# A change to a kernel

A Trainium2 kernel in Tile. Each change is traced through the code before it is run; then its result is given, and at the end why.

## The inputs

From the reference program:

~~~python
D_MODEL = 1024
BATCH = 1
SEQ = 2048
DEPTH = 1
D_MIX = D_MODEL
D_REC = D_MIX // 2
D_ATT = D_MIX - D_REC
N_LRU_BLOCKS = 8
LRU_BLOCK = D_REC // N_LRU_BLOCKS
LRU_C = 8.0
CONV_WIDTH = 4
HEAD_DIM = 64
N_HEADS = D_ATT // HEAD_DIM
DILATED_PATTERNS = ((128, 1), (512, 4), (2048, 16))
ROPE_THETA = 10000.0
NORM_EPS = 1e-6
NEG_INF = -1e30
D_IN_PROJ = 2 * D_REC + 4 * D_ATT
SPLIT_IDX = (D_REC, 2 * D_REC, 2 * D_REC + D_ATT, 2 * D_REC + 2 * D_ATT, 2 * D_REC + 3 * D_ATT)
kernel_name = 'hymba_rglru_dilated_attn_layer'
_drawn_inputs = setup_inputs
def setup_inputs(seed: int = 0) -> dict:
    key = jax.random.key(seed)
    ks = jax.random.split(key, 20)
    D = D_MODEL
    nrm = lambda k, shape, fan_in: jax.random.normal(k, shape, jnp.float32) * fan_in ** -0.5
    x = jax.random.normal(ks[0], (BATCH, SEQ, D), jnp.float32)
    c = jax.random.normal(ks[1], (BATCH, D), jnp.float32)
    offsets = jax.random.randint(ks[2], (BATCH, 1), 0, 4096, dtype=jnp.int32)
    positions = offsets + jnp.arange(SEQ, dtype=jnp.int32)[None, :]
    w_ada = nrm(ks[3], (DEPTH, D, 3 * D), D) * 0.5
    b_ada = 0.02 * jax.random.normal(ks[4], (DEPTH, 3 * D), jnp.float32)
    norm_pre = 1.0 + 0.1 * jax.random.normal(ks[5], (DEPTH, D), jnp.float32)
    norm_post = 1.0 + 0.1 * jax.random.normal(ks[6], (DEPTH, D), jnp.float32)
    w_in = nrm(ks[7], (DEPTH, D, D_IN_PROJ), D)
    conv_w = nrm(ks[8], (DEPTH, CONV_WIDTH, D_REC), CONV_WIDTH)
    conv_b = 0.02 * jax.random.normal(ks[9], (DEPTH, D_REC), jnp.float32)
    w_rg_a = nrm(ks[10], (DEPTH, N_LRU_BLOCKS, LRU_BLOCK, LRU_BLOCK), LRU_BLOCK)
    b_rg_a = 0.02 * jax.random.normal(ks[11], (DEPTH, D_REC), jnp.float32)
    w_rg_x = nrm(ks[12], (DEPTH, N_LRU_BLOCKS, LRU_BLOCK, LRU_BLOCK), LRU_BLOCK)
    b_rg_x = 0.02 * jax.random.normal(ks[13], (DEPTH, D_REC), jnp.float32)
    a_c = jax.random.uniform(ks[14], (DEPTH, D_REC), jnp.float32, 0.9, 0.999)
    a_base = a_c ** (1.0 / LRU_C)
    lru_lambda = jnp.log(a_base) - jnp.log1p(-a_base)
    norm_rec = 1.0 + 0.1 * jax.random.normal(ks[15], (DEPTH, D_REC), jnp.float32)
    norm_att = 1.0 + 0.1 * jax.random.normal(ks[16], (DEPTH, D_ATT), jnp.float32)
    w_out = nrm(ks[17], (DEPTH, D_MIX, D), D_MIX)
    return {'x': x, 'c': c, 'positions': positions, 'w_ada': w_ada, 'b_ada': b_ada,
            'norm_pre': norm_pre, 'norm_post': norm_post, 'w_in': w_in, 'conv_w': conv_w,
            'conv_b': conv_b, 'w_rg_a': w_rg_a, 'b_rg_a': b_rg_a, 'w_rg_x': w_rg_x,
            'b_rg_x': b_rg_x, 'lru_lambda': lru_lambda, 'norm_rec': norm_rec,
            'norm_att': norm_att, 'w_out': w_out}
def setup_inputs(seed=0):
    import zlib
    import numpy as np
    out = dict(_drawn_inputs(seed))
    spreads = {}
    factors = {'conv_b': 4.177,
     'b_rg_a': 52.13,
     'b_rg_x': 24.328,
     'norm_rec': 10.729,
     'norm_att': 4.854,
     'w_rg_a': 2.7}
    for name, (base, spread) in spreads.items():
        noise = np.random.default_rng([zlib.crc32(name.encode()), seed]).standard_normal(out[name].shape)
        drawn = base * np.exp(spread * noise) if base else spread * noise
        out[name] = __import__('jax').numpy.asarray(drawn.astype(out[name].dtype))
    for name, factor in factors.items():
        out[name] = (out[name] * factor).astype(out[name].dtype)
    return out
~~~

## The kernel

This version passes the check below. Parts that the changes do not touch are left out, as marked.

~~~python
import math
from contextlib import ExitStack
import concourse.bass as bass
import concourse.tile as tile
from concourse import mybir
F32 = mybir.dt.float32
F32R = mybir.dt.float32r
I32 = mybir.dt.int32
AF = mybir.ActivationFunctionType
ALU = mybir.AluOpType
AX = mybir.AxisListType
PSUM = bass.MemoryType.PSUM
DRAM = bass.MemoryType.DRAM
P = 128
T = 2048
D = 1024
KC = D // P
DR = 512
E_IN = 3072
NH = 8
CH = 512
# ... lines 22 to 24 left out
OXA, OGA, OQ, OK_, OV, OGB = 0, 512, 1024, 1536, 2048, 2560
VW = 65
# ... lines 27 to 29 left out
TWO_PI_2 = round((2.0 * math.pi - TWO_PI_1) / _q) * _q
TWO_PI_3 = 2.0 * math.pi - TWO_PI_1 - TWO_PI_2
INV_TWO_PI = 1.0 / (2.0 * math.pi)
MAGIC = 12582912.0
class Layer:
    def __init__(self, tc, io):
# ... lines 36 to 41 stand in the diff
        nc.sync.dma_start(self.ident, io["ident"])
        rows = ld.tile([80, P], F32, name="rows")
        r = 0
        spans = {}
        for name, n in (("c", 8), ("b_ada", 24), ("norm_pre", 8), ("conv_w", 16), ("conv_b", 4),
                        ("b_rg_a", 4), ("b_rg_x", 4), ("lru_lambda", 4), ("norm_rec", 4), ("norm_att", 4)):
            src = io[name]
            src = src.rearrange("a (k p) -> (a k) p", p=P) if len(src.shape) == 2 else \
# ... lines 50 to 52 left out
            r += n
        cp = ps.tile([P, 512], F32, name="cp", tag="mm")
        nc.tensor.transpose(cp[:, 0:80], rows, self.ident[0:80, 0:80])
        self.cols = pool.tile([P, 80], F32, name="cols")
        nc.vector.tensor_copy(self.cols, cp[:, 0:80])
# ... lines 58 to 69 stand in the diff
        nc.vector.memset(self.tiny, 2.0 ** -114)
        self.halfpi = pool.tile([P, 1], F32, name="halfpi")
        nc.vector.memset(self.halfpi, math.pi / 2)
        self.silu_c = pool.tile([P, KC], F32, name="silu_c")
        nc.scalar.activation(self.silu_c, self.col["c"], AF.Sigmoid)
        nc.vector.tensor_mul(self.silu_c, self.silu_c, self.col["c"])
        self.G = pool.tile([P, KC], F32, name="G")
        self.S = pool.tile([P, KC], F32, name="S")
        self.GP = pool.tile([P, D], F32, name="GP")
        self.ss_rec = pool.tile([P, T // P], F32, name="ss_rec")
        self.negc8 = pool.tile([P, 4], F32, name="negc8")
        self.c8 = pool.tile([P, 4], F32, name="c8")
    def softplus(self, ld):
        nc = self.nc
        lam = self.col["lru_lambda"]
        v = nc.vector
        az = ld.tile([P, 4], F32, name="az")
        v.tensor_scalar(az, lam, -1.0, None, ALU.mult)
        v.tensor_tensor(az, az, lam, ALU.max)
        y = ld.tile([P, 4], F32, name="spy")
        nc.scalar.activation(y, az, AF.Exp, scale=-1.0)
        d = ld.tile([P, 4], F32, name="spd")
        v.tensor_scalar(d, y, 2.0, None, ALU.add)
        v.reciprocal(d, d)
        s = ld.tile([P, 4], F32, name="sps")
        v.tensor_mul(s, y, d)
        s2 = ld.tile([P, 4], F32, name="sps2")
        v.tensor_mul(s2, s, s)
        acc = ld.tile([P, 4], F32, name="spacc")
        v.tensor_scalar(acc, s2, 1.0 / 17.0, 1.0 / 15.0, ALU.mult, ALU.add)
        for n in (13, 11, 9, 7, 5, 3, 1):
            v.tensor_mul(acc, acc, s2)
            v.tensor_scalar(acc, acc, 1.0 / n, None, ALU.add)
        v.tensor_mul(acc, acc, s)
        v.tensor_scalar(acc, acc, 2.0, None, ALU.mult)
        z = ld.tile([P, 4], F32, name="spz")
        v.tensor_scalar(z, lam, -1.0, 0.0, ALU.mult, ALU.max)
        v.tensor_add(acc, acc, z)
        v.tensor_scalar(self.c8, acc, LRU_C, None, ALU.mult)
        v.tensor_scalar(self.negc8, acc, -LRU_C, None, ALU.mult)
    def gate_weights(self, pool, ld):
# ... lines 111 to 117 stand in the diff
                    st[64 * two:64 * two + 64, :, 64 * two:64 * two + 64],
                    io[nm].rearrange("a (j two) p q -> two p (a j) q", two=2)[two])
            hi = pool.tile([P, 4, P], F32R, name=nm + "_h")
            lo = pool.tile([P, 4, P], F32R, name=nm + "_l")
# ... lines 122 to 153 stand in the diff
        nc.vector.memset(ones, 1.0)
        nc.sync.dma_start(self.GP, self.io["norm_post"].to_broadcast([P, D]))
        for half in range(2):
            gp = ps.tile([P, 512], F32, name="gp", tag="mm")
            for k in range(4):
                dg = ld.tile([P, P], F32, name="dg")
                nc.vector.tensor_scalar(dg, self.ident, g[:, 4 * half + k:4 * half + k + 1], None, ALU.mult)
                nc.tensor.matmul(gp[:, k * P:(k + 1) * P], lhsT=ones, rhs=dg, start=True, stop=True)
            sl = slice(half * 512, half * 512 + 512)
            nc.vector.tensor_tensor(self.GP[:, sl], gp, self.GP[:, sl], ALU.mult)
# ... lines 164 to 183 stand in the diff
        v.tensor_mul(cos, s, s)
# ... lines 185 to 197 stand in the diff
            nc.sync.dma_start(x, self.io["x"][0][r0:r0 + P, :])
            for n in range(2):
                sq = xp.tile([P, CH], F32, name="sq", tag="sq", bufs=1)
                nc.scalar.activation(sq, x[:, n * CH:(n + 1) * CH], AF.Square, accum_out=ss2[:, t, n:n + 1])
            xs.append(x)
        nc.vector.tensor_reduce(ss, ss2, AX.X, ALU.add)
        nc.scalar.activation(ss, ss, AF.Sqrt, scale=1.0 / D, bias=self.eps)
# ... lines 205 to 210 stand in the diff
                nc.tensor.transpose(pt[:, t * P:(t + 1) * P], xs[t][:, k * P:(k + 1) * P], self.ident)
            g, s = self.G[:, k:k + 1], self.S[:, k:k + 1]
            nc.scalar.activation(hh[:, k, :], pt, AF.Identity, scale=g, bias=s)
            hf = xp.tile([P, CH], F32, name="hf", tag="hf", bufs=2)
# ... lines 215 to 228 stand in the diff
                oh, ol = wh[:, kk, :], wl[:, kk, :]
                if rotary:
# ... lines 231 to 240 stand in the diff
        (wh, wl), (hh, hl) = w, h
        o = ps.tile([P, CH], F32, name=name, tag="mm")
        sl = slice(s * P, (s + 1) * P)
        for k in range(KC):
            nc.tensor.matmul(o, lhsT=wh[:, k, sl], rhs=hh[:, k, :], start=k == 0, stop=False)
            nc.tensor.matmul(o, lhsT=wh[:, k, sl], rhs=hl[:, k, :], start=False, stop=False)
            nc.tensor.matmul(o, lhsT=wl[:, k, sl], rhs=hh[:, k, :], start=False, stop=k == KC - 1)
        return o
    def tmajor(self, ps, w, h, t, name):
        nc = self.nc
        (wh, wl), (hh, hl) = w, h
        o = ps.tile([P, CH], F32, name=name, tag="mm")
        sl = slice(t * P, (t + 1) * P)
        for k in range(KC):
            nc.tensor.matmul(o[:, 0:256], lhsT=hh[:, k, sl], rhs=wh[:, k, :], start=k == 0, stop=False)
# ... lines 256 to 380 stand in the diff
        for s in range(2):
            nc.sync.dma_start(kl[64 * s:64 * s + 64, :].bitcast(F32),
                              self.qk_s["k"][2 * pr + s, 1].rearrange("two c t -> (two c) t"))
        outs = [op.tile([P, 16, 2, 66], F32, name=f"o{p}") for p in range(3)]
        vts = []
        for s in range(2):
# ... lines 387 to 389 left out
            for half in range(2):
                rows = slice(64 * half, 64 * half + 64)
                nc.sync.dma_start(qs[rows, :].bitcast(F32), self.qk_s["q"][h, half ^ s].rearrange("two c t -> (two c) t"))
                nc.sync.dma_start(kh[rows, :].bitcast(F32), self.qk_s["k"][h, 0].rearrange("two c t -> (two c) t"))
            hi = slice(64 * s, 64 * s + 64)
            for p in range(3):
# ... lines 396 to 410 left out
                elif p == 1:
                    units = [(4 * n + r, slice(512 * n + r, 512 * n + 512, 4),
                              slice(512 * max(n - 1, 0) + r, 512 * n + 512, 4), 4 * max(n - 1, 0) + r, 4 * n + r)
                             for n in range(4) for r in range(4)]
                else:
                    units = [(r, slice(r, T, 16), slice(r, T, 16), r, r) for r in range(16)]
                for g in self.groups(units):
# ... lines 418 to 427 stand in the diff
                self.transposed(wk, ps, todo[i - lag1])
            if 0 <= i - lag2:
                ctx = todo[i - lag2]
                if "args" in ctx:
                    self.values(wk, ps, ctx)
                else:
                    self.store_pair(ctx["pair"], ctx["outs"])
    def store_pair(self, pr, outs):
        nc = self.nc
        for p in range(3):
            src = outs[p]
            dst = self.o_s[p][:, 2 * pr:2 * pr + 2, :]
# ... lines 440 to 459 left out
        g, qs, kh, kl, hi, vt, out, s = ctx["args"]
        sp = ps.tile([P, 512], F32, name="sp", tag="s")
        for (b, qsl, ksl, bp, bc), o, n in g:
# ... lines 463 to 491 left out
        g, qs, kh, kl, hi, vt, out, s = ctx["args"]
        pT = ctx["pT"]
        pv = ps.tile([P, 4, 66], F32, name="pvo", tag="pv")
        for k, ((b, qsl, ksl, bp, bc), o, n) in enumerate(g):
# ... lines 496 to 514 left out
        nc.scalar.activation(out, ss, AF.Sqrt, scale=1.0 / n, bias=self.eps)
        nc.vector.reciprocal(out, out)
    def final_tile(self, ld, wk, ps, b, out):
        nc = self.nc
        v = nc.vector
        r0 = b * P
        rows = slice(r0, r0 + P)
# ... lines 522 to 524 left out
        gb = ld.tile([P, DR], F32, name="gbt")
        nc.sync.dma_start(gb, self.gb_s[rows, :])
        ya = ld.tile([P, 2, 4, P], F32R, name="yat")
        for kind in range(2):
            nc.sync.dma_start(ya[:, kind].bitcast(F32), self.y_s[kind, :, rows].rearrange("(j p) t -> p j t", p=P))
        x = ld.tile([P, D], F32, name="xt")
        nc.sync.dma_start(x, self.io["x"][0][rows, :])
        ra = wk.tile([P, 1], F32, name="ra")
# ... lines 533 to 566 left out
        sq = wk.tile([P, D], F32, name="fsq")
        nc.scalar.activation(sq[:, 0:DR], y, AF.Square, accum_out=ssb)
        self.rsqrt_mean(ssb, ssb, DR)
        py = ps.tile([P, 512], F32, name="pyT", tag="tr")
        for j in range(4):
            nc.tensor.transpose(py[:, j * P:(j + 1) * P], y[:, j * P:(j + 1) * P], self.ident)
        yh = wk.tile([P, 4, P], F32R, name="ybh")
        yl = wk.tile([P, 4, P], F32R, name="ybl")
        nc.scalar.copy(yh.rearrange("p j t -> p (j t)"), py)
        v.tensor_tensor(yl.rearrange("p j t -> p (j t)"), py, yh.rearrange("p j t -> p (j t)").bitcast(F32), ALU.subtract)
        for n in range(2):
            pb = ps.tile([P, 512], F32, name="pmixb", tag="mm")
            sl = slice(n * 512, n * 512 + 512)
# ... lines 580 to 582 left out
                nc.tensor.matmul(pb, lhsT=yl[:, j], rhs=self.wo_h[:, 4 + j, sl], start=False, stop=j == 3)
            v.scalar_tensor_tensor(mixa[:, sl], pb, ssb, mixa[:, sl], ALU.mult, ALU.add)
        ssm = wk.tile([P, 1], F32, name="ssm")
        nc.scalar.activation(sq, mixa, AF.Square, accum_out=ssm)
        self.rsqrt_mean(ssm, ssm, D)
# ... lines 588 to 600 stand in the diff
            self.y_s = dr.tile([2, DR, T], F32R, name="y_s").bitcast(F32)
            self.o_s = [dr.tile([T, NH, 66], F32, name=f"o_s{p}") for p in range(3)]
            halo = const.tile([P, 4, 3], F32, name="halo")
# ... lines 604 to 664 stand in the diff
        self.last = pools[-1][0]
        self.i = 0
    def tile(self, shape, dt, name, tag):
        if tag == "mm":
            pool = self.turn[self.i % len(self.turn)]
            self.i += 1
            return pool.tile(shape, dt, name=name, tag=tag, bufs=sum(p is pool for p in self.turn))
        return self.last.tile(shape, dt, name=name, tag=tag, bufs=2)
_INS = ["x", "c", "positions", "w_ada", "b_ada", "norm_pre", "norm_post", "w_in", "conv_w", "conv_b",
        "w_rg_a", "b_rg_a", "w_rg_x", "b_rg_x", "lru_lambda", "norm_rec", "norm_att", "w_out"]
def _constants():
    import numpy as np
    ident = np.eye(P, dtype=np.float32)
# ... lines 678 to 684 stand in the diff
def kernel(**inputs):
    import numpy as np
    import concourse.bacc as bacc
    from concourse.bass_utils import run_bass_kernel_spmd
    nc = bacc.Bacc("TRN2", target_bir_lowering=False, num_devices=1)
    arrays, io = {}, {}
    named = {n: np.ascontiguousarray(inputs[n]) for n in _INS}
    named.update(_constants())
    for name, a in named.items():
        arrays[f"in_{name}"] = a
        io[name] = nc.dram_tensor(f"in_{name}", a.shape, mybir.dt.from_np(a.dtype), kind="ExternalInput").ap()
# ... lines 696 to 700 left out
~~~

## The check

Each version is built for the chip and then run in the instruction-level simulator with its race detector on. The run must end, and the outputs must be finite and agree with the reference within bounds. A version can fail by a data race, a semaphore race, a deadlock, NaN or inf, wrong values, a read of memory that it has not written, or a refusal by the build. The simulator fills memory that was never written with NaN and refuses most reads of bytes that still belong to an earlier tile. Tile gives a tile its slot at its first write; tiles of one tag take their slots in the order in which the code first writes them, while other ready work may be reordered; a deadlock over slots is found when the kernel is built. The race detector takes semaphore waits and drains, with what follows from them, as order. Queue order serves between TensorE's matmuls and transposes, except in the row-tile case below; on another engine it does not order a compute instruction's write after an earlier compute instruction's read, whatever the distance. It also counts as data races, when nothing orders them, two engines on one PSUM bank and 32-partition quadrant, reads included; two matmuls from different row tiles of one tiling mode into one bank and quadrant; and two Pool instructions in which different Q7 cores both read or both write the same 16 partitions, the cores being counted from each operand's start partition. A wait on an engine's compute instruction covers its earlier compute instructions. Most reads of SBUF or PSUM bytes last written under another tensor's name are refused, padding included.

## Change 1, to the kernel above

~~~diff
--- before.py
+++ after.py
@@ -36,6 +36,16 @@
         self.tc = tc
         self.nc = tc.nc
         self.io = io
+        self.now = 0
+        self.later = []
+    def defer(self, steps, fn):
+        self.later.append((self.now + steps, fn))
+    def tick(self, n=1):
+        self.now += n
+        due = [f for t, f in self.later if t <= self.now]
+        self.later = [(t, f) for t, f in self.later if t > self.now]
+        for f in due:
+            f()
     def constants(self, pool, ld, ps):
         nc, io = self.nc, self.io
         self.ident = pool.tile([P, P], F32, name="ident")
@@ -58,12 +68,10 @@
         self.col = {k: self.cols[:, a:a + n] for k, (a, n) in spans.items()}
         self.freq = pool.tile([P, 1], F32, name="freq")
         nc.sync.dma_start(self.freq, io["freq"])
-        self.mask = pool.tile([P, 512], F32, name="mask")
+        self.mask = pool.tile([P, 256], F32, name="mask")
         nc.sync.dma_start(self.mask, io["mask"])
-        self.onez = pool.tile([P, 8], F32, name="onez")
-        for h in range(4):
-            nc.vector.memset(self.onez[:, 2 * h:2 * h + 1], 1.0)
-            nc.vector.memset(self.onez[:, 2 * h + 1:2 * h + 2], 0.0)
+        self.ones = pool.tile([P, 1], F32, name="ones")
+        nc.vector.memset(self.ones, 1.0)
         self.eps = pool.tile([P, 1], F32, name="eps")
         nc.vector.memset(self.eps, EPS)
         self.tiny = pool.tile([P, 1], F32, name="tiny")
@@ -111,7 +119,7 @@
         nc, io = self.nc, self.io
         self.gw = {}
         for nm in ("w_rg_a", "w_rg_x"):
-            st = ld.tile([P, 4, P], F32, name=nm + "_st", tag="gst")
+            st = ld.tile([P, 4, P], F32, name=nm + "_st", tag="xc")
             nc.vector.memset(st, 0.0)
             for two in range(2):
                 nc.sync.dma_start(
@@ -122,32 +130,47 @@
             nc.vector.tensor_copy(hi, st)
             nc.vector.tensor_tensor(lo, st, hi.bitcast(F32), ALU.subtract)
             self.gw[nm] = (hi, lo)
-    def ada_cols(self, wada, ps, part, tag):
-        nc = self.nc
-        acc = ps.tile([P, 512], F32, name=f"ada{part}", tag=tag)
-        for e4 in range(4):
-            w = wada.tile([P, KC, 256], F32, name="wada", tag="wh" if e4 % 2 else "wl")
-            nc.sync.dma_start(
-                w, self.io["w_ada"][0][:, part * D + e4 * 256:part * D + (e4 + 1) * 256].rearrange(
+    def ada_scale_shift(self, hp, tags, ps, ld):
+        nc = self.nc
+        ba = self.col["b_ada"]
+        acc = [ps.tile([P, 512], F32, name=f"ada{n}", tag="mm") for n in range(2)]
+        sc = ld.tile([P, KC], F32, name="sc")
+        for e in range(2):
+            for part in (1, 0):
+                w = hp.tile([P, KC, 512], F32, name="wada", tag=tags[part])
+                col = part * D + e * 512
+                for k4 in range(2):
+                    nc.sync.dma_start(
+                        w[:, 4 * k4:4 * k4 + 4], self.io["w_ada"][0][k4 * 512:(k4 + 1) * 512, col:col + 512].rearrange(
+                            "(k p) e -> p k e", p=P))
+                for s in range(4):
+                    j = 4 * e + s
+                    for k in range(KC):
+                        nc.tensor.matmul(acc[part][:, j:j + 1], lhsT=w[:, k, s * P:(s + 1) * P],
+                                         rhs=self.silu_c[:, k:k + 1], start=k == 0, stop=k == KC - 1)
+                sl = slice(4 * e, 4 * e + 4)
+                if part:
+                    nc.vector.tensor_add(sc[:, sl], acc[1][:, sl], ba[:, KC + 4 * e:KC + 4 * e + 4])
+                    nc.vector.scalar_tensor_tensor(self.G[:, sl], sc[:, sl], 1.0, self.col["norm_pre"][:, sl],
+                                                   ALU.add, ALU.mult)
+                else:
+                    nc.vector.tensor_add(self.S[:, sl], acc[0][:, sl], ba[:, sl])
+    def ada_gate(self, wp, ps, ld):
+        nc = self.nc
+        a = ps.tile([P, 512], F32, name="ada2", tag="mm")
+        for e in range(4):
+            w = []
+            for k4 in range(2):
+                st = wp.tile([P, 4, 256], F32, name="wst", bufs=self.wst_bufs)
+                col = 2 * D + e * 256
+                nc.sync.dma_start(st, self.io["w_ada"][0][k4 * 512:(k4 + 1) * 512, col:col + 256].rearrange(
                     "(k p) e -> p k e", p=P))
+                w.append(st)
             for s in range(2):
-                j = 2 * e4 + s
+                j = 2 * e + s
                 for k in range(KC):
-                    nc.tensor.matmul(acc[:, j:j + 1], lhsT=w[:, k, s * P:(s + 1) * P],
+                    nc.tensor.matmul(a[:, j:j + 1], lhsT=w[k // 4][:, k % 4, s * P:(s + 1) * P],
                                      rhs=self.silu_c[:, k:k + 1], start=k == 0, stop=k == KC - 1)
-        return acc
-    def ada_scale_shift(self, wada, ps, ld):
-        nc = self.nc
-        ba = self.col["b_ada"]
-        a = self.ada_cols(wada, ps, 1, "mm")
-        sc = ld.tile([P, KC], F32, name="sc")
-        nc.vector.tensor_add(sc, a[:, 0:KC], ba[:, KC:2 * KC])
-        nc.vector.scalar_tensor_tensor(self.G, sc, 1.0, self.col["norm_pre"], ALU.add, ALU.mult)
-        b = self.ada_cols(wada, ps, 0, "mm")
-        nc.vector.tensor_add(self.S, b[:, 0:KC], ba[:, 0:KC])
-    def ada_gate(self, wada, ps, ld):
-        nc = self.nc
-        a = self.ada_cols(wada, ps, 2, "mm")
         g = ld.tile([P, KC], F32, name="gcol")
         nc.vector.tensor_add(g, a[:, 0:KC], self.col["b_ada"][:, 2 * KC:3 * KC])
         ones = ld.tile([P, P], F32, name="onesq")
@@ -164,20 +187,20 @@
     def trig(self, pool, wk, c):
         nc = self.nc
         v = nc.vector
-        pi = wk.tile([P, CH], I32, name="pos_i", tag="tr0")
+        pi = wk.tile([P, CH], I32, name="pos_i", tag="ac")
         nc.sync.dma_start(pi, self.io["positions"][:, c * CH:(c + 1) * CH].to_broadcast([P, CH]))
-        a = wk.tile([P, CH], F32, name="ang", tag="tr1")
+        a = wk.tile([P, CH], F32, name="ang", tag="bs")
         v.tensor_copy(a, pi)
         v.tensor_scalar(a, a, self.freq, None, ALU.mult)
-        n = wk.tile([P, CH], F32, name="turns", tag="tr2")
+        n = wk.tile([P, CH], F32, name="turns", tag="as_")
         v.tensor_scalar(n, a, INV_TWO_PI, MAGIC, ALU.mult, ALU.add)
         v.tensor_scalar(n, n, MAGIC, None, ALU.subtract)
         for part in (TWO_PI_1, TWO_PI_2, TWO_PI_3):
             v.scalar_tensor_tensor(a, n, -part, a, ALU.mult, ALU.add)
-        s = wk.tile([P, CH], F32, name="sin_h", tag="tr2")
+        s = wk.tile([P, CH], F32, name="sin_h", tag="as_")
         nc.scalar.activation(s, a, AF.Sin, scale=0.5)
         nc.scalar.activation(a, a, AF.Abs)
-        ch = wk.tile([P, CH], F32, name="cos_h", tag="tr3")
+        ch = wk.tile([P, CH], F32, name="cos_h", tag="bc")
         nc.scalar.activation(ch, a, AF.Sin, scale=-0.5, bias=self.halfpi)
         cos = pool.tile([P, CH], F32, name=f"cos{c}", tag="cos", bufs=2)
         sin = pool.tile([P, CH], F32, name=f"sin{c}", tag="sin", bufs=2)
@@ -185,13 +208,11 @@
         v.tensor_scalar(cos, cos, -2.0, 1.0, ALU.mult, ALU.add)
         v.scalar_tensor_tensor(sin, s, 2.0, ch, ALU.mult, ALU.mult)
         return cos, sin
-    def prep(self, hpool, tag, xp, sm, ps, c):
-        nc = self.nc
-        hh = hpool.tile([P, KC, CH], F32R, name=f"hh{c}", tag=tag + "h")
-        hl = hpool.tile([P, KC, CH], F32R, name=f"hl{c}", tag=tag + "l")
+    def prep_x(self, xp, c):
+        nc = self.nc
         xs = []
-        ss2 = sm.tile([P, 4, 2], F32, name="ss2")
-        ss = sm.tile([P, 4], F32, name="ss")
+        ss2 = xp.tile([P, 4, 2], F32, name="ss2", tag="ss2", bufs=1)
+        ss = xp.tile([P, 4], F32, name="ss", tag="ss", bufs=1)
         for t in range(4):
             x = xp.tile([P, D], F32, name="x", tag="x")
             r0 = c * CH + t * P
@@ -205,6 +226,11 @@
         nc.vector.reciprocal(ss, ss)
         for t in range(4):
             nc.vector.tensor_scalar(xs[t], xs[t], ss[:, t:t + 1], None, ALU.mult)
+        return xs
+    def prep_h(self, hpool, tag, xp, ps, xs, c):
+        nc = self.nc
+        hh = hpool.tile([P, KC, CH], F32R, name=f"hh{c}", tag=tag + "h")
+        hl = hpool.tile([P, KC, CH], F32R, name=f"hl{c}", tag=tag + "l")
         for k in range(KC):
             pt = ps.tile([P, CH], F32, name="xT", tag="tr")
             for t in range(4):
@@ -215,14 +241,17 @@
             nc.vector.tensor_scalar(hf, pt, g, s, ALU.mult, ALU.add)
             nc.gpsimd.tensor_tensor(hl[:, k, :], hf, hh[:, k, :].bitcast(F32), ALU.subtract)
         return hh, hl
-    def weights(self, wp, col, rotary=False, src=None, scale=None):
+    def weights(self, wp, wst, col, rotary=False, col2=None):
         nc = self.nc
         wh = wp.tile([P, KC, 256], F32R, name="wh")
         wl = wp.tile([P, KC, 256], F32R, name="wl")
         for k4 in range(2):
-            st = wp.tile([P, 4, 256], F32, name="wst", bufs=self.wst_bufs)
+            st = wst.tile([P, 4, 256], F32, name="wst", bufs=self.wst_bufs)
             rows = slice(k4 * 512, (k4 + 1) * 512)
-            nc.sync.dma_start(st, (src or self.io["w_in"])[0][rows, col:col + 256].rearrange("(k p) e -> p k e", p=P))
+            n = 256 if col2 is None else P
+            for o, cc in ((0, col), (P, col2)) if col2 is not None else ((0, col),):
+                nc.sync.dma_start(st[:, :, o:o + n],
+                                  self.io["w_in"][0][rows, cc:cc + n].rearrange("(k p) e -> p k e", p=P))
             for k in range(4):
                 kk = 4 * k4 + k
                 i = st[:, k, :]
@@ -231,10 +260,9 @@
                     i = i.rearrange("p (h two c) -> p two h c", two=2, c=32)
                     oh = oh.rearrange("p (two h c) -> p two h c", two=2, c=32)
                     ol = ol.rearrange("p (two h c) -> p two h c", two=2, c=32)
-                if scale is not None:
-                    nc.vector.tensor_scalar(st[:, k, :], st[:, k, :], scale(kk), None, ALU.mult)
                 nc.vector.tensor_copy(oh, i)
-                nc.gpsimd.tensor_tensor(ol, i, oh.bitcast(F32), ALU.subtract)
+                eng = nc.vector if kk % 3 == 2 else nc.gpsimd
+                eng.tensor_tensor(ol, i, oh.bitcast(F32), ALU.subtract)
         return wh, wl
     def fmajor(self, ps, w, h, s, name):
         nc = self.nc
@@ -256,125 +284,140 @@
             nc.tensor.matmul(o[:, 0:256], lhsT=hh[:, k, sl], rhs=wl[:, k, :], start=False, stop=False)
             nc.tensor.matmul(o[:, 0:256], lhsT=hl[:, k, sl], rhs=wh[:, k, :], start=False, stop=k == KC - 1)
         return o
-    def qk_group(self, wp, rw, ps, hs, which, quad, chunks):
-        nc = self.nc
-        w = self.weights(wp, (OQ if which == "q" else OK_) + 256 * quad, rotary=True)
-        for c in chunks:
-            cos, sin = self.cs[c]
-            a = self.fmajor(ps, w, hs[c], 0, "pa")
-            b = self.fmajor(ps, w, hs[c], 1, "pb")
-            ac = rw.tile([P, CH], F32, name="ac")
-            bs = rw.tile([P, CH], F32, name="bs")
-            as_ = rw.tile([P, CH], F32, name="as_")
-            bc = rw.tile([P, CH], F32, name="bc")
-            nc.vector.tensor_tensor(ac, a, cos, ALU.mult)
-            nc.vector.tensor_tensor(as_, a, sin, ALU.mult)
-            nc.vector.tensor_tensor(bs, b, sin, ALU.mult)
-            nc.vector.tensor_tensor(bc, b, cos, ALU.mult)
-            nc.gpsimd.tensor_tensor(ac, ac, bs, ALU.subtract)
-            nc.vector.tensor_tensor(bc, bc, as_, ALU.add)
-            for part, f in ((0, ac), (1, bc)):
-                hi = rw.tile([P, CH], F32R, name="rhi")
-                lo = rw.tile([P, CH], F32R, name="rlo")
-                nc.scalar.copy(hi, f)
-                nc.gpsimd.tensor_tensor(lo, f, hi.bitcast(F32), ALU.subtract)
-                for kind, tl in ((0, hi), (1, lo)):
-                    nc.sync.dma_start(
-                        self.qk_s[which][4 * quad:4 * quad + 4, kind, part, :, c * CH:(c + 1) * CH],
-                        tl.bitcast(F32))
-    def v_group(self, wp, rw, ps, hs, quad, chunks):
-        nc = self.nc
-        w = self.weights(wp, OV + 256 * quad)
-        for c in chunks:
-            for t in range(4):
-                o = self.tmajor(ps, w, hs[c], t, "pv")
-                ov = o[:, 0:256].rearrange("p (h d) -> p h d", d=64)
-                vr = rw.tile([P, 4, VW], F32, name="vr")
-                nc.scalar.copy(vr[:, :, 0:64], ov)
-                nc.vector.memset(vr[:, :, 64:65], 1.0)
-                r0 = c * CH + t * P
-                nc.sync.dma_start(self.v_s[r0:r0 + P, 4 * quad:4 * quad + 4, :], vr)
-    def gb_group(self, wp, rw, ps, hs, half, chunks):
-        nc = self.nc
-        w = self.weights(wp, OGB + 256 * half)
-        for c in chunks:
-            for t in range(4):
-                o = self.tmajor(ps, w, hs[c], t, "pgb")
-                sg = rw.tile([P, 256], F32, name="sgb")
-                nc.scalar.activation(sg, o[:, 0:256], AF.Sigmoid)
-                nc.vector.tensor_tensor(sg, sg, o[:, 0:256], ALU.mult)
-                r0 = c * CH + t * P
-                nc.sync.dma_start(self.gb_s[r0:r0 + P, 256 * half:256 * half + 256], sg)
-    def rec_group(self, wp, rw, ps, hs, pair, chunks, gtag, stag):
-        nc = self.nc
-        v = nc.vector
-        w = self.weights(wp, OXA + 256 * pair)
-        wg = self.weights(wp, OGA + 256 * pair)
+    def qk(self, rw, ps, h, w, which, quad, c):
+        nc = self.nc
+        cos, sin = self.cs[c]
+        ac = rw.tile([P, CH], F32, name="ac")
+        bs = rw.tile([P, CH], F32, name="bs")
+        as_ = rw.tile([P, CH], F32, name="as_")
+        bc = rw.tile([P, CH], F32, name="bc")
+        a = self.fmajor(ps, w, h, 0, "pa")
+        nc.vector.tensor_tensor(ac, a, cos, ALU.mult)
+        nc.vector.tensor_tensor(as_, a, sin, ALU.mult)
+        self.tick()
+        b = self.fmajor(ps, w, h, 1, "pb")
+        nc.vector.tensor_tensor(bs, b, sin, ALU.mult)
+        nc.vector.tensor_tensor(bc, b, cos, ALU.mult)
+        nc.gpsimd.tensor_tensor(ac, ac, bs, ALU.subtract)
+        nc.vector.tensor_tensor(bc, bc, as_, ALU.add)
+        for part, f in ((0, ac), (1, bc)):
+            hi = rw.tile([P, CH], F32R, name="rhi")
+            lo = rw.tile([P, CH], F32R, name="rlo")
+            nc.scalar.copy(hi, f)
+            eng = nc.gpsimd if part else nc.vector
+            eng.tensor_tensor(lo, f, hi.bitcast(F32), ALU.subtract)
+            for kind, tl in ((0, hi), (1, lo)):
+                nc.sync.dma_start(
+                    self.qk_s[which][4 * quad:4 * quad + 4, kind, part, :, c * CH:(c + 1) * CH], tl.bitcast(F32))
+        self.tick()
+    def v(self, rw, ps, h, w, quad, c):
+        nc = self.nc
+        for t in range(4):
+            o = self.tmajor(ps, w, h, t, "pv")
+            vr = rw.tile([P, 4, VW], F32, name="vr", bufs=2)
+            nc.scalar.copy(vr[:, :, 0:64], o[:, 0:256].rearrange("p (h d) -> p h d", d=64))
+            nc.gpsimd.memset(vr[:, :, 64:65], 1.0)
+            r0 = c * CH + t * P
+            nc.sync.dma_start(self.v_s[r0:r0 + P, 4 * quad:4 * quad + 4, :], vr)
+            if t % 2:
+                self.tick()
+    def gb(self, rw, ps, h, w, half, c):
+        nc = self.nc
+        for t in range(4):
+            o = self.tmajor(ps, w, h, t, "pgb")
+            sg = rw.tile([P, 256], F32, name="sgb", bufs=2)
+            nc.scalar.activation(sg, o[:, 0:256], AF.Sigmoid)
+            nc.vector.tensor_tensor(sg, sg, o[:, 0:256], ALU.mult)
+            r0 = c * CH + t * P
+            nc.sync.dma_start(self.gb_s[r0:r0 + P, 256 * half:256 * half + 256], sg)
+            if t % 2:
+                self.tick()
+                yield
+    def conv(self, rp, ps, h, w, blk, j, c):
+        nc, v = self.nc, self.nc.vector
         cw = self.col["conv_w"]
-        for c in chunks:
-            for s in range(2):
-                j = 2 * pair + s
-                o = self.fmajor(ps, w, hs[c], s, "pxa")
-                xr = rw.tile([P, CH + 3], F32, name="xr")
-                nc.scalar.copy(xr[:, 3:], o)
-                if c == 0:
-                    v.memset(xr[:, 0:3], 0.0)
-                else:
-                    v.tensor_copy(xr[:, 0:3], self.halo[j])
-                v.tensor_copy(self.halo[j], xr[:, CH:CH + 3])
-                xc = rw.tile([P, CH], F32, name="xc")
-                nc.scalar.activation(xc, o, AF.Identity, scale=cw[:, 12 + j:13 + j], bias=self.col["conv_b"][:, j:j + 1])
-                for k in range(3):
-                    v.scalar_tensor_tensor(xc, xr[:, k:k + CH], cw[:, 4 * k + j:4 * k + j + 1], xc, ALU.mult, ALU.add)
-                xh = rw.tile([P, CH], F32R, name="xh")
-                xl = rw.tile([P, CH], F32R, name="xl")
-                v.tensor_copy(xh, xc)
-                nc.gpsimd.tensor_tensor(xl, xc, xh.bitcast(F32), ALU.subtract)
-                gts = []
-                for nm, bn in (("w_rg_a", "b_rg_a"), ("w_rg_x", "b_rg_x")):
-                    gh, gl = self.gw[nm]
-                    g = ps.tile([P, CH], F32, name="g_" + nm, tag=gtag)
-                    nc.tensor.matmul(g, lhsT=gh[:, j, :], rhs=xh, start=True, stop=False)
-                    nc.tensor.matmul(g, lhsT=gh[:, j, :], rhs=xl, start=False, stop=False)
-                    nc.tensor.matmul(g, lhsT=gl[:, j, :], rhs=xh, start=False, stop=True)
-                    gt = rw.tile([P, CH], F32, name="gt_" + nm)
-                    nc.scalar.activation(gt, g, AF.Sigmoid, bias=self.col[bn][:, j:j + 1])
-                    gts.append(gt)
-                r, i = gts
-                og = self.fmajor(ps, wg, hs[c], s, "pga")
-                sg = rw.tile([P, CH], F32, name="sga")
-                nc.scalar.activation(sg, og, AF.Sigmoid)
-                v.tensor_tensor(sg, sg, og, ALU.mult)
-                a = rw.tile([P, CH], F32, name="a")
-                nc.scalar.activation(a, r, AF.Exp, scale=self.negc8[:, j:j + 1])
-                nc.scalar.activation(r, r, AF.Tanh, scale=self.c8[:, j:j + 1])
-                m = rw.tile([P, CH], F32, name="m")
-                nc.scalar.activation(m, a, AF.Square)
-                v.scalar_tensor_tensor(m, m, 1.0, r, ALU.add, ALU.mult)
-                nc.scalar.activation(m, m, AF.Sqrt, bias=self.tiny)
-                nc.gpsimd.tensor_tensor(i, i, xc, ALU.mult)
-                v.tensor_tensor(m, m, i, ALU.mult)
-                y = rw.tile([P, CH], F32, name="y")
-                v.tensor_tensor_scan(y, a, m, 0.0 if c == 0 else self.hlast[j], ALU.mult, ALU.add)
-                v.tensor_copy(self.hlast[j], y[:, CH - 1:CH])
-                v.tensor_tensor(y, y, sg, ALU.mult)
-                yh = rw.tile([P, CH], F32R, name="yh", tag="xh")
-                yl = rw.tile([P, CH], F32R, name="yl", tag="xl")
-                nc.scalar.copy(yh, y)
-                nc.gpsimd.tensor_tensor(yl, y, yh.bitcast(F32), ALU.subtract)
-                for kind, tl in ((0, yh), (1, yl)):
-                    nc.sync.dma_start(self.y_s[kind, j * P:(j + 1) * P, c * CH:(c + 1) * CH], tl.bitcast(F32))
-                sq = rw.tile([P, CH], F32, name="ysq", tag="sga")
-                nc.scalar.activation(sq, y, AF.Square)
-                pss = ps.tile([P, CH], F32, name="pss", tag=stag)
-                for t in range(4):
-                    nc.tensor.matmul(pss[:, t:t + 1], lhsT=sq[:, t * P:(t + 1) * P], rhs=self.onez[:, 0:1],
-                                     start=True, stop=True)
-                dst = self.ss_rec[:, 4 * c:4 * c + 4]
-                if j == 0:
-                    v.tensor_copy(dst, pss[:, 0:4])
-                else:
-                    v.tensor_tensor(dst, dst, pss[:, 0:4], ALU.add)
+        o = self.fmajor(ps, w, h, blk, "pxa")
+        xr = rp.tile([P, CH + 3], F32, name="xr")
+        nc.scalar.copy(xr[:, 3:], o)
+        if c == 0:
+            v.memset(xr[:, 0:3], 0.0)
+        else:
+            v.tensor_copy(xr[:, 0:3], self.halo[j])
+        v.tensor_copy(self.halo[j], xr[:, CH:CH + 3])
+        xc = rp.tile([P, CH], F32, name="xc")
+        nc.scalar.activation(xc, o, AF.Identity, scale=cw[:, 12 + j:13 + j], bias=self.col["conv_b"][:, j:j + 1])
+        for k in range(3):
+            v.scalar_tensor_tensor(xc, xr[:, k:k + CH], cw[:, 4 * k + j:4 * k + j + 1], xc, ALU.mult, ALU.add)
+        xh = rp.tile([P, CH], F32R, name="xh")
+        xl = rp.tile([P, CH], F32R, name="xl")
+        v.tensor_copy(xh, xc)
+        nc.gpsimd.tensor_tensor(xl, xc, xh.bitcast(F32), ALU.subtract)
+        self.tick()
+        return {"j": j, "c": c, "rp": rp, "xc": xc, "xh": xh, "xl": xl}
+    def lru_gates(self, ps, u):
+        nc = self.nc
+        j = u["j"]
+        for nm in ("w_rg_a", "w_rg_x"):
+            gh, gl = self.gw[nm]
+            g = ps.tile([P, CH], F32, name="g_" + nm, tag="mm")
+            nc.tensor.matmul(g, lhsT=gh[:, j, :], rhs=u["xh"], start=True, stop=False)
+            nc.tensor.matmul(g, lhsT=gh[:, j, :], rhs=u["xl"], start=False, stop=False)
+            nc.tensor.matmul(g, lhsT=gl[:, j, :], rhs=u["xh"], start=False, stop=True)
+            u[nm] = g
+    def ga(self, ps, h, wg, blk, u):
+        og = self.fmajor(ps, wg, h, blk, "pga")
+        u["ga"] = u["rp"].tile([P, CH], F32, name="ga")
+        self.nc.scalar.copy(u["ga"], og)
+        self.tick()
+    def lru(self, ps, us):
+        nc, v = self.nc, self.nc.vector
+        for u in us:
+            j, rp = u["j"], u["rp"]
+            for nm, bn, t in (("w_rg_a", "b_rg_a", "r"), ("w_rg_x", "b_rg_x", "i")):
+                u[t] = rp.tile([P, CH], F32, name="gate_" + t)
+                nc.scalar.activation(u[t], u[nm], AF.Sigmoid, bias=self.col[bn][:, j:j + 1])
+            u["sg"] = rp.tile([P, CH], F32, name="a")
+            nc.scalar.activation(u["sg"], u["ga"], AF.Sigmoid)
+            v.tensor_tensor(u["ga"], u["ga"], u["sg"], ALU.mult)
+            nc.gpsimd.tensor_tensor(u["i"], u["i"], u["xc"], ALU.mult)
+        for u in us:
+            j, rp = u["j"], u["rp"]
+            u["a"] = rp.tile([P, CH], F32, name="a")
+            nc.scalar.activation(u["a"], u["r"], AF.Exp, scale=self.negc8[:, j:j + 1])
+            nc.scalar.activation(u["r"], u["r"], AF.Tanh, scale=self.c8[:, j:j + 1])
+            u["m"] = rp.tile([P, CH], F32, name="m")
+            nc.scalar.activation(u["m"], u["a"], AF.Square)
+            v.scalar_tensor_tensor(u["m"], u["m"], 1.0, u["r"], ALU.add, ALU.mult)
+        for u in us:
+            j, c, rp, m, a = u["j"], u["c"], u["rp"], u["m"], u["a"]
+            nc.scalar.activation(m, m, AF.Sqrt, bias=self.tiny)
+            v.tensor_tensor(m, m, u["i"], ALU.mult)
+            y = u["i"]
+            v.tensor_tensor_scan(y, a, m, 0.0 if c == 0 else self.hlast[j], ALU.mult, ALU.add)
+            v.tensor_copy(self.hlast[j], y[:, CH - 1:CH])
+            v.tensor_tensor(y, y, u["ga"], ALU.mult)
+            yh = rp.tile([P, CH], F32R, name="yh", tag="xh")
+            yl = rp.tile([P, CH], F32R, name="yl", tag="xl")
+            nc.scalar.copy(yh, y)
+            nc.gpsimd.tensor_tensor(yl, y, yh.bitcast(F32), ALU.subtract)
+            for kind, tl in ((0, yh), (1, yl)):
+                nc.sync.dma_start(self.y_s[kind, j * P:(j + 1) * P, c * CH:(c + 1) * CH], tl.bitcast(F32))
+            sq = u["r"]
+            nc.scalar.activation(sq, y, AF.Square)
+        self.defer(2, lambda: self.lru_norms(ps, us))
+    def lru_norms(self, ps, us):
+        nc, v = self.nc, self.nc.vector
+        pss = ps.tile([P, CH], F32, name="pss", tag="mm")
+        for t in range(4):
+            for n, u in enumerate(us):
+                nc.tensor.matmul(pss[:, t:t + 1], lhsT=u["r"][:, t * P:(t + 1) * P], rhs=self.ones,
+                                 start=n == 0, stop=n == len(us) - 1)
+        c = us[0]["c"]
+        dst = self.ss_rec[:, 4 * c:4 * c + 4]
+        if us[0]["j"] == 0:
+            v.tensor_copy(dst, pss[:, 0:4])
+        else:
+            v.tensor_tensor(dst, dst, pss[:, 0:4], ALU.add)
     def attention_pair(self, ap, op, pr):
         nc = self.nc
         kl = ap.tile([P, T], F32R, name="kl", bufs=1)
@@ -418,10 +461,12 @@
                     yield {"n": self.count, "args": (g, qs, kh, kl, hi, vts[p], outs[p], s)}
                     self.count += 1
         yield {"pair": pr, "outs": outs}
-    def attention(self, ap, wk, op, ps, pairs):
+    def attention(self, ap, wk, op, ps, pairs, filler, every):
         todo = [ctx for pr in pairs for ctx in self.attention_pair(ap, op, pr)]
         lag1, lag2 = 2, 3
         for i in range(len(todo) + lag2):
+            if i % every == 0:
+                next(filler, None)
             if i < len(todo) and "args" in todo[i]:
                 self.scores(wk, ps, todo[i])
             if 0 <= i - lag1 < len(todo) and "args" in todo[i - lag1]:
@@ -588,13 +633,28 @@
         v.scalar_tensor_tensor(mixa, mixa, ssm, self.GP, ALU.mult, ALU.mult)
         nc.gpsimd.tensor_tensor(mixa, mixa, x, ALU.add)
         nc.sync.dma_start(out[0][rows, :], mixa)
+    def late(self, ps, h, wp, wst, rp, c):
+        for j in range(4):
+            w = self.weights(wp, wst, OXA + P * j, col2=OGA + P * j)
+            u = self.conv(rp, ps, h, w, 0, j, c)
+            yield
+            self.ga(ps, h, w, 1, u)
+            self.lru_gates(ps, u)
+            self.lru(ps, [u])
+            yield
+        for half in range(2):
+            w = self.weights(wp, wst, OGB + 256 * half)
+            yield from self.gb(wst, ps, h, w, half, c)
+        self.tick(2)
     def run(self, out):
         tc, nc = self.tc, self.nc
         self.wst_bufs = 3
         with ExitStack() as top:
-            const = top.enter_context(tc.tile_pool(name="const", bufs=1))
-            dr = top.enter_context(tc.tile_pool(name="dr", bufs=1, space=DRAM))
-            psm = top.enter_context(tc.tile_pool(name="psm", bufs=2, space=PSUM))
+            def pool(stack, name, bufs=1, **kw):
+                return stack.enter_context(tc.tile_pool(name=name, bufs=bufs, **kw))
+            const = pool(top, "const")
+            dr = pool(top, "dr", space=DRAM)
+            psm = pool(top, "psm", space=PSUM)
             self.qk_s = {n: dr.tile([NH, 2, 2, 32, T], F32R, name=n + "_s").bitcast(F32) for n in "qk"}
             self.v_s = dr.tile([T, NH, VW], F32, name="v_s")
             self.gb_s = dr.tile([T, DR], F32, name="gb_s")
@@ -604,61 +664,96 @@
             hlast = const.tile([P, 4], F32, name="hlast")
             self.halo = [halo[:, j, :] for j in range(4)]
             self.hlast = [hlast[:, j:j + 1] for j in range(4)]
-            with ExitStack() as proj:
-                gwp = proj.enter_context(tc.tile_pool(name="gwp", bufs=1))
-                wp = proj.enter_context(tc.tile_pool(name="wp", bufs=2))
-                rec = proj.enter_context(tc.tile_pool(name="rec", bufs=1))
-                h0p = proj.enter_context(tc.tile_pool(name="h0p", bufs=1))
-                with ExitStack() as p1:
-                    h1p = p1.enter_context(tc.tile_pool(name="h1p", bufs=1))
-                    psx = p1.enter_context(tc.tile_pool(name="psx", bufs=2, space=PSUM))
-                    rw = p1.enter_context(tc.tile_pool(name="rw", bufs=1))
-                    xp = p1.enter_context(tc.tile_pool(name="xp", bufs=4))
-                    tg = p1.enter_context(tc.tile_pool(name="tg", bufs=1))
-                    with tc.tile_pool(name="ld", bufs=1) as ld:
-                        self.constants(const, ld, psm)
-                        self.ada_scale_shift(wp, psm, ld)
-                        self.softplus(ld)
-                        self.gate_weights(gwp, ld)
-                        self.ada_gate(wp, psm, ld)
-                    cosp = p1.enter_context(tc.tile_pool(name="cosp", bufs=1))
-                    ps2 = Banks((psm, 2), (psx, 4))
-                    self.cs = {}
-                    hs = {}
+            right = top.enter_context(ExitStack())
+            wst = pool(right, "wst", side="right")
+            gwp = pool(right, "gwp", side="right")
+            wpa = pool(right, "wpa", side="right")
+            reca = pool(right, "reca", side="right")
+            h1p = pool(right, "h1p", side="right")
+            with ExitStack() as p1:
+                psx = pool(p1, "psx", space=PSUM)
+                wpb = pool(p1, "wpb")
+                recb = pool(p1, "recb")
+                h0p = pool(p1, "h0p")
+                rw = pool(p1, "rw")
+                cosp = pool(p1, "cosp", 2)
+                xp = pool(p1, "xp", 4)
+                ps = Banks((psm, 2), (psx, 4))
+                hs, self.cs = {}, {}
+                def slot(c):
+                    return (h1p, "s1") if c % 2 else (h0p, "s0")
+                def prep(c):
+                    self.cs[c] = self.trig(cosp, rw, c)
+                    hs[c] = self.prep_h(*slot(c), xp, ps, self.prep_x(xp, c), c)
+                with tc.tile_pool(name="ld", bufs=1) as ld:
+                    self.constants(const, ld, ps)
+                    xs = self.prep_x(xp, 0)
+                    wq = self.weights(wpa, wst, OQ, rotary=True)
+                    wk = self.weights(wpb, wst, OK_, rotary=True)
+                    self.softplus(ld)
+                    self.cs[0] = self.trig(cosp, rw, 0)
+                    self.ada_scale_shift(h1p, ("s1h", "s1l"), ps, ld)
+                    hs[0] = self.prep_h(*slot(0), xp, ps, xs, 0)
+                    self.gate_weights(gwp, reca)
                     for half in range(2):
-                        chunks = (2 * half, 2 * half + 1)
-                        for c in chunks:
-                            self.cs[c] = self.trig(cosp, tg, c)
-                            hp, tag = (h0p, "s0") if c in (0, 3) else (h1p, f"s{c}")
-                            hp, tag = (h0p, "s0") if c in (0, 3) else (h1p, "s1")
-                            hs[c] = self.prep(hp, tag, xp, tg, ps2, c)
+                        c0, c1 = 2 * half, 2 * half + 1
+                        recs = (c0, c1) if half == 0 else (c0,)
                         for quad in range(2):
-                            self.qk_group(wp, rw, ps2, hs, "q", quad, chunks)
-                            self.qk_group(wp, rw, ps2, hs, "k", quad, chunks)
-                        for quad in range(2):
-                            self.v_group(wp, rw, ps2, hs, quad, chunks)
+                            if half or quad:
+                                wq = self.weights(wpa, wst, OQ + 256 * quad, rotary=True)
+                                wk = self.weights(wpb, wst, OK_ + 256 * quad, rotary=True)
+                            for c in (c0, c1):
+                                self.qk(rw, ps, hs[c], wq, "q", quad, c)
+                                if c == c0 and quad == 0:
+                                    prep(c1)
+                                self.qk(rw, ps, hs[c], wk, "k", quad, c)
+                        if half == 0:
+                            self.ada_gate(wst, ps, ld)
+                        wv = [self.weights(wp, wst, OV + 256 * q) for q, wp in enumerate((wpa, wpb))]
+                        for c in (c0, c1):
+                            for q in range(2):
+                                self.v(rw, ps, hs[c], wv[q], q, c)
                         for pair in range(2):
-                            self.rec_group(wp, rec, ps2, hs, pair, chunks, "mm", "mm")
-                        for hf in range(2):
-                            self.gb_group(wp, rw, ps2, hs, hf, chunks)
+                            wx = self.weights(wpa, wst, OXA + 256 * pair)
+                            wg = self.weights(wpb, wst, OGA + 256 * pair)
+                            for c in recs:
+                                us = [self.conv(rp, ps, hs[c], wx, s, 2 * pair + s, c)
+                                      for s, rp in enumerate((reca, recb))]
+                                for s, u in enumerate(us):
+                                    self.ga(ps, hs[c], wg, s, u)
+                                    self.lru_gates(ps, u)
+                                self.lru(ps, us)
+                        wb = [self.weights(wp, wst, OGB + 256 * q) for q, wp in enumerate((wpa, wpb))]
+                        for c in recs:
+                            for q in range(2):
+                                for _ in self.gb(wst, ps, hs[c], wb[q], q, c):
+                                    pass
+                            if c == 0:
+                                prep(2)
+                    self.tick(4)
             with ExitStack() as at:
-                ap = at.enter_context(tc.tile_pool(name="ap", bufs=2))
-                wk = at.enter_context(tc.tile_pool(name="wk", bufs=3))
-                op = at.enter_context(tc.tile_pool(name="op", bufs=1))
-                psa = at.enter_context(tc.tile_pool(name="psa", bufs=2, space=PSUM))
-                ps3 = Banks((psm, 2), (psa, 0))
+                kw = {"reuse_waits": "tile"}
+                ap = pool(at, "ap", 2, **kw)
+                wk = pool(at, "wk", 3, **kw)
+                op = pool(at, "op", **kw)
+                psa = pool(at, "psa", 2, space=PSUM, **kw)
+                ps = Banks((psm, 2), (psa, 0))
                 self.count = 0
-                self.attention(ap, wk, op, ps3, range(4))
+                filler = self.late(ps, hs[3], wpa, wst, reca, 3)
+                self.attention(ap, wk, op, ps, range(4), filler, 9)
+                for _ in filler:
+                    pass
+            right.close()
             with ExitStack() as fin:
-                wop = fin.enter_context(tc.tile_pool(name="wop", bufs=1))
-                stp = fin.enter_context(tc.tile_pool(name="stp", bufs=2))
-                ld = fin.enter_context(tc.tile_pool(name="fld", bufs=2))
-                wk = fin.enter_context(tc.tile_pool(name="fwk", bufs=2))
-                psf = fin.enter_context(tc.tile_pool(name="psf", bufs=2, space=PSUM))
+                wop = pool(fin, "wop", side="right")
+                stp = pool(fin, "stp", 2, side="right")
+                ld = pool(fin, "fld", 2)
+                wk = pool(fin, "fwk", 2)
+                psf = pool(fin, "psf", 2, space=PSUM)
                 self.out_weights(wop, stp)
-                ps4 = Banks((psm, 2), (psf, 4))
+                ps = Banks((psm, 2), (psf, 4))
                 for b in range(T // P):
-                    self.final_tile(ld, wk, ps4, b, out)
+                    self.final_tile(ld, wk, ps, b, out)
 class Banks:
     def __init__(self, *pools):
         self.turn = [p for p, n in pools for _ in range(n)]
@@ -678,7 +773,7 @@
     freq = (10000.0 ** (-np.arange(32) / 32)).astype(np.float32)
     i = np.arange(P)[:, None]
     j = np.arange(P)[None, :]
-    mask = np.zeros((P, 512), np.float32)
+    mask = np.zeros((P, 256), np.float32)
     mask[:, 0:128] = np.where(j >= i, 0.0, -1e30)
     mask[:, 128:256] = np.where(j <= i, 0.0, -1e30)
     return {"ident": ident, "freq": np.tile(freq, 4)[:, None].copy(), "mask": mask}
~~~

### Trace

1. Hunks, in order.
- `defer`/`tick`: delayed emission of `lru_norms`.
- `mask` shrinks to [128,256]; `onez` becomes `ones` [128,1].
- Gate staging takes tag `xc` in `reca`.
- `ada_scale_shift` stages in `h1p` tags `s1h`/`s1l` with two `mm` tiles; `ada_gate` stages in `wst`.
- `trig` uses `rw` tags `ac`, `bs`, `as_`, `bc`.
- `prep` is split; `ss2`, `ss` move to `xp`.
- `weights`: own staging pool, `col2`, `ol` on VectorE when `kk % 3 == 2`.
- `qk`, `v`, `gb` per chunk; the recurrence is split into `conv`, `ga`, `lru_gates`, `lru`, `lru_norms`.
- `attention` pulls a filler every 9 steps.
- `late` does chunk 3; new pools, `side="right"`, `reuse_waits`.
- The host mask shrinks to 256 columns.

2. Removed constants. The readers of `mask` in `scores` are left out, as is any other reader of `onez`. The dropped columns 256:512 held zeros only. `ones` is written by `memset(self.ones, 1.0)` in `constants`, ahead of the first `lru_norms`.

3. `ada_scale_shift`. `w` is 8×512×4 = 16384 B, equal to `hh`. Two DMAs fill k 0:4 and 4:8. The order is (e0,p1), (e0,p0), (e1,p1), (e1,p0), one slot per tag, each freed by its 32 matmuls. Does `start` at j=4 harm columns 0:4? The Trainium skill, "PSUM — Partial Sum Buffer", says such a matmul clears bits and not data, and each column's group ends at k=7 before the next starts. VectorE reads `acc[1][:, 0:4]` while e=1 writes the same bank; both touch one tile, and Tile orders two engines on a tile's bank. Bias slices are 8:12 and 12:16 for scale, 0:4 and 4:8 for shift, as before. `G` and `S` are complete before `prep_h(0)`.

4. Staging. `wst` has 3 slots. `ada_gate` holds 2 per e, with columns 2048+256e and `w[k // 4][:, k % 4]` covering k 0..7. With `col2`, `st[:, :, 0:128]` takes `OXA+128j` and `st[:, :, 128:256]` takes `OGA+128j`, so all 256 columns are written. `conv` uses block 0 and `ga` block 1, which match. The new VectorE subtract has two SBUF inputs from partition 0 and, when rotary, three free dims (2,4,32).

5. Shared tags with one slot. In `trig`, `turns` (`as_`) is last read by the third `scalar_tensor_tensor`, before `sin_h` is written. `prep(c1)` sits between two complete `qk` calls, so no `rw` tile is live across it. `cos2` takes the slot of `cos0` and `cos3` that of `cos1`, both after every `qk` of half 0. `hh2` (`s0`) follows `gb` of chunk 0, the last reader of `hs[0]`. `hh3` (`s1`) comes in half 1, after `gb` of chunk 1. `wpa` and `wpb` are reloaded only after the loops that read them.

6. `lru` tags. `u["sg"]` and `u["a"]` share tag `a`; `sg` is last read by `v.tensor_tensor(u["ga"], u["ga"], u["sg"], ...)` in the first loop. `yh`/`yl` reuse `xh`/`xl`, last read in `lru_gates`. `y = u["i"]` is overwritten by the scan after `m * i` has read it, and `sq = u["r"]` after `m` has read the tanh. Both are accesses to one tile, which Tile orders. The arithmetic equals the old block.

7. Deferred norms: can a new `gate_r` be written while the old one waits for a reader emitted later? In the main loop `lru` defers by 2. The next two `conv` calls tick once each, so `lru_norms` is emitted after the second `conv`, before the next `lru`. After pair 1, two `gb` ticks fire it. In `late`, j+1 ticks in `conv` and in `ga`, so it fires before `lru_gates`. For j=3 the ticks at t=1 and t=3 of `gb` fire it. No cycle forms.

8. `ss_rec`. Pair 0 has `us[0]["j"] == 0` and copies j0+j1; pair 1 adds j2+j3. Chunk 3 copies at j=0 and adds j=1..3. Each column's group in `pss` (n=0 start, n=1 stop) closes before t+1 starts. `halo[j]` and `hlast[j]` see c=0,1 in half 0, c=2 in half 1 and c=3 in `late`, which is ascending for each j.

9. PSUM. The projection phase has `psm` mm 2, `psx` mm 4 and tr 2, so 8 banks. One recurrence step allocates conv0, conv1, pss, og0, ga0, gx0, og1, ga1, gx1. The four gates stay live until `lru`, over five consecutive turns. Any six turns hold 2 `psm` and 4 `psx` tiles, so gx1 needs only a tile six turns back, here pss or earlier, whose reader is already emitted. In `late` mm has 2 slots: og is freed by `scalar.copy`, pss by the add, then both gates fit and `lru` follows at once. The printed attention tags `s` and `pv` are in `psa`; the tag in `transposed` is left out.

10. SBUF in the projection phase, bytes per partition, rounded to 32.
- const: 512+320+1024+4096+64+64+11×32 = 6432.
- right: `wst` 12288+2048, `gwp` 8192, `wpa` 16384, `reca` 8×2048+2080 = 18464, `h1p` 32768; total 90144.
- p1: `wpb` 16384, `recb` 18464, `h0p` 32768, `rw` 12288+2×1056 = 14400, `cosp` 8192, `xp` 16384+2048+4096+64 = 22592; total 112800.
- `ld`: 3×512+9×32 = 1824.

The sum is 211200. The Trainium skill, "SBUF — State Buffer", gives about 208 KiB usable. The margin is about 1,600 B, so the printed tiles fit.

11. SBUF in attention. const and right keep 96576 B, leaving 116416 B. `kl` 8192 and `outs` 3×8448 = 25344 leave 82880 B. The shapes of `qs`, `kh`, `vts` and the `wk` tiles are left out, so the total cannot be formed. The final phase follows `right.close()`.

12. Filler. `late` yields 8+4 = 12 times, and `for _ in filler` drains the rest. It touches `hs[3]`, `wpa`, `wst`, `reca`, `gwp`, const and `psm`, all open until `right.close()`; none belongs to `p1`. Its DRAM writes go to `y_s` and `gb_s` of chunk 3, which `final_tile` reads. q, k and v of chunk 3 are produced in half 1, where the loops run over `(c0, c1)`. The effect of `reuse_waits="tile"` on bytes freed by `p1` is builder behaviour.

13. New Pool work. `gpsimd.memset(vr[:, :, 64:65], 1.0)` writes SBUF from partition 0. The Pool subtracts also start at partition 0 on all operands, so each core keeps its own 16 partitions. `vr` is fully written, columns 0:64 and 64, before its DMA.

14. Weighing. No printed line yields a fault on any schedule. The remaining risks, in the order met, are a space refusal (margin about 1,600 B, attention total unknown), an unseen reader of `mask` or `onez`, and a race under `reuse_waits`. The riskiest new access is the deferred read of `u["r"]` in `lru_norms`. It is closed by `self.defer(2, ...)` together with the `self.tick()` calls in `conv` and `ga`, which emit it before the next `gate_r` write. The version is expected to pass.

Verdict before the run: it passes the check (chance of passing: 62 in 100).

### Result

The version passed the check.

## Why change 1 passed

A near version deadlocked:

~~~text
DeadlockException: Deadlock detected!
Tile g_w_rg_x_6521 (needed by I-6522, InstMatmult from kernel.py::360) is waiting for a slot of tag 'mm' of pool 'psm' (bufs=2); all of that tag's slots are held by g_w_rg_a_6517, pga_6490.
Tile ga_6515 (needed by I-6516, InstTensorCopy from kernel.py::367) is waiting for a slot of tag 'ga' (without tag= or offset=, a tile's tag is its name) of pool 'reca' (bufs=1); all of that tag's slots are held by ga_6249.
Tile gate_r_6782 (needed by I-6783, InstActivation from kernel.py::375) is waiting for a slot of tag 'gate_r' (without tag= or offset=, a tile's tag is its name) of pool 'reca' (bufs=1); all of that tag's slots are held by gate_r_6774.
[cut]
~~~

From that version to this one (the hunks that bear on the fault; 6 others are left out):

~~~diff
--- before.py
+++ after.py
@@ -632,16 +635,12 @@
         nc.sync.dma_start(out[0][rows, :], mixa)
     def late(self, ps, h, wp, wst, rp, c):
-        for pair in range(2):
-            w = self.weights(wp, wst, OXA + 256 * pair)
-            us = []
-            for s in range(2):
-                us.append(self.conv(rp[s], ps, h, w, 2 * pair + s, c))
-                yield
-            w = self.weights(wp, wst, OGA + 256 * pair)
-            for s in range(2):
-                self.ga(ps, h, w, us[s])
-                self.lru_gates(ps, us[s])
-                yield
-            self.lru(ps, us)
+        for j in range(4):
+            w = self.weights(wp, wst, OXA + P * j, col2=OGA + P * j)
+            u = self.conv(rp, ps, h, w, 0, j, c)
+            yield
+            self.ga(ps, h, w, 1, u)
+            self.lru_gates(ps, u)
+            self.lru(ps, [u])
+            yield
         for half in range(2):
             w = self.weights(wp, wst, OGB + 256 * half)
@@ -741,5 +740,5 @@
                 ps = Banks((psm, 2), (psa, 0))
                 self.count = 0
-                filler = self.late(ps, hs[3], wpa, wst, (reca, reca), 3)
+                filler = self.late(ps, hs[3], wpa, wst, reca, 3)
                 self.attention(ap, wk, op, ps, range(4), filler, 9)
                 for _ in filler:
~~~

The tight place is `late`. Each tag of `reca` has one slot, and `mm` has two (`Banks((psm, 2), (psa, 0))`). The deciding rule is Tile's: a slot is freed only after its tile's last access, and tiles of one tag are first written in code order. The message gives the slot counts.

The near version passed `(reca, reca)` and ran two units through `self.lru(ps, us)`. `gate_r_6782`, likely the second unit's, waits for `gate_r_6774`, which is last read in `lru_norms`. That call needs the first unit's last loop in `lru`, which is held up in the cycle below.

`ga_6515` waits for `ga_6249`, last read by `v.tensor_tensor(y, y, u["ga"], ALU.mult)`. That needs the first unit's `a` tile, which comes after the second unit's `sg` in tag `a`, and `sg` reads `ga_6515`. `pga_6490`, likely the source of that copy, stays live beside `g_w_rg_a_6517`, so `g_w_rg_x_6521` finds both `mm` slots held. This deadlock is found at build time and gives no program.

The passing version calls `self.lru(ps, [u])` right after `self.lru_gates(ps, u)`. One unit is live in `reca`, and its two gates fill the two slots. The ticks in `conv` and `ga` emit `lru_norms` before the next `gate_r`. The main loop keeps two units safely through `(reca, recb)` and six `mm` slots. A chip run: not run.

The trace in hindsight. Steps 7 and 9 decided it: they cover the `gate_r` and `mm` waits in the near version's message. The trace never states that `late` keeps a single unit in `reca`, which is what those steps depend on. The sum 211200 B recounts correctly.

Steps 2, 9 and 11 noted left-out lines, and step 12 left `reuse_waits` open. The pass settles these for the build and the simulator: both phases fit, no unseen reader of `mask` or `onez` broke, and no race was reported.

To carry over. When a stage written for several units, each with its own one-slot pool, is moved to a phase with fewer pools or PSUM slots, count the tiles of each tag that are live together. Check that a held tile's last reader does not depend on the tile waiting for its slot.
